# A change to a kernel

A Trainium2 kernel in Tile. Each change is traced through the code before it is run; then its result is given, and at the end why.

## The inputs

From the reference program:

~~~python
D_MODEL = 1024
BATCH = 1
SEQ = 512
DEPTH = 4
N_MIXERS = 3
N_A = (DEPTH + 2) // 3
N_B = (DEPTH + 1) // 3
N_C = DEPTH // 3
ROPE_THETA = 10000.0
RMS_EPS = 1e-6
NEG_INF = -1e30
ADA_INIT_STD = 0.02
MLA_HEADS = 8
MLA_NOPE = 128
MLA_ROPE = 64
MLA_V = 128
MLA_Q_LORA = 256
MLA_KV_LORA = 128
MLA_BLOCK_Q = 128
MLA_WIDTH = MLA_HEADS * MLA_V
MLA_IN = MLA_Q_LORA + MLA_KV_LORA + MLA_ROPE + MLA_WIDTH
SWA_HEADS = 16
SWA_KV_HEADS = 2
SWA_HEAD_DIM = 64
SWA_WINDOW = 128
SWA_BLOCK_Q = 128
SWA_WIDTH = SWA_HEADS * SWA_HEAD_DIM
SWA_KV_W = SWA_KV_HEADS * SWA_HEAD_DIM
SWA_IN = SWA_WIDTH + 2 * SWA_KV_W + SWA_WIDTH
NSA_HEADS = 16
NSA_KV_HEADS = 4
NSA_HEAD_DIM = 64
NSA_CMP_BLOCK = 32
NSA_CMP_STRIDE = 16
NSA_CMP_HIDDEN = 128
NSA_SEL_BLOCK = 64
NSA_N_SELECT = 16
NSA_WINDOW = 512
NSA_BLOCK_Q = 64
NSA_FORCE_BONUS = 1e4
NSA_WIDTH = NSA_HEADS * NSA_HEAD_DIM
NSA_KV_W = NSA_KV_HEADS * NSA_HEAD_DIM
NSA_IN = NSA_WIDTH + 6 * NSA_KV_W + 3 * NSA_HEADS + NSA_WIDTH
~~~

The reference program's inputs, by name, type and shape:

~~~text
x: float32 [1, 512, 1024]
c: float32 [1, 1024]
positions: int32 [1, 512]
norm_g: float32 [4, 1024]
ada_w: float32 [4, 1024, 3072]
ada_b: float32 [4, 3072]
mla_w_in: float32 [2, 1024, 1472]
mla_q_norm_g: float32 [2, 256]
mla_kv_norm_g: float32 [2, 128]
mla_w_q_b: float32 [2, 256, 1536]
mla_w_kv_b: float32 [2, 128, 2048]
mla_w_out: float32 [2, 1024, 1024]
swa_w_in: float32 [1, 1024, 2304]
swa_sinks: float32 [1, 16]
swa_w_out: float32 [1, 1024, 1024]
nsa_w_in: float32 [1, 1024, 3632]
nsa_cmp_pos: float32 [1, 32, 64]
nsa_w_cmp_k1: float32 [1, 2048, 128]
nsa_w_cmp_k2: float32 [1, 128, 64]
nsa_w_cmp_v1: float32 [1, 2048, 128]
nsa_w_cmp_v2: float32 [1, 128, 64]
nsa_w_out: float32 [1, 1024, 1024]
final_norm_g: float32 [1024]
~~~

## The kernel

This version passes the check below. Parts that the changes do not touch are left out, as marked.

~~~python
from collections import deque
from contextlib import ExitStack
import numpy as np
import concourse.bass as bass
import concourse.tile as tile
from concourse import mybir
F32 = mybir.dt.float32
F32R = mybir.dt.float32r
I32 = mybir.dt.int32
AF = mybir.ActivationFunctionType
OP = mybir.AluOpType
PSUM = bass.MemoryType.PSUM
DEPTH = 4
D = 1024
S = 512
P = 128
NT = S // P
KT = D // P
EPS = 1e-6
NEG = -1e30
MLA_IN = 1472
SWA_IN = 2304
NSA_IN = 3632
WB = 8
BANKS = ((2, 3, 2, 1), (2, 3, 2, 1), (2, 3, 2, 1))
RB = 5
PE_ADA = {0: 2}
ACT_K = (1, 3, 5, 6, 7)
INV_FREQ_BITS = [
# ... lines 30 to 33 left out
def _two_pi_parts():
    rest, parts = 6.283185307179586, []
    for bits in (7, 9, 9, 20):
        m, e = np.frexp(rest)
        q = np.ldexp(np.round(np.ldexp(m, bits)), int(e) - bits)
        parts.append(float(q))
        rest -= q
    return parts
def dr(ap, off, dims):
    return bass.AP(tensor=ap.tensor, offset=ap.offset + off, ap=[list(d) for d in dims])
class K:
    def __init__(self, ctx, tc, A, out, layers=DEPTH):
        self.ctx, self.tc, self.nc, self.A, self.out = ctx, tc, tc.nc, A, out
        self.layers = layers
        self.fill, self.mods = deque(), deque()
        self.run()
    def split_dve(self, hi, lo, src):
        self.nc.scalar.activation(hi, src, AF.Copy)
        self.nc.vector.tensor_sub(lo, src, hi.bitcast(F32))
    def mm3(self, out, ah, al, bh, bl, start, stop):
        mm = self.nc.tensor.matmul
        mm(out, ah, bh, start=start, stop=False, skip_group_check=True)
        mm(out, ah, bl, start=False, stop=False, skip_group_check=True)
        mm(out, al, bh, start=False, stop=stop, skip_group_check=True)
    def rsqrt(self, half, n, y):
        nc = self.nc
        nc.vector.tensor_scalar(y.bitcast(I32), half.bitcast(I32), -0.5, 1593268703.0 - 2.0 ** 31, op0=OP.mult, op1=OP.add)
        t = self.small.tile([P, n], F32, name="rs_t", tag=f"rs_t{n}")
        for _ in range(3):
            if n == 1:
                nc.vector.scalar_tensor_tensor(t, y, half, y, op0=OP.mult, op1=OP.mult)
                nc.vector.tensor_scalar(y, t, -1.5, y, op0=OP.add, op1=OP.mult)
            else:
                nc.vector.tensor_mul(t, y, y)
                nc.vector.tensor_mul(t, t, half)
                nc.vector.scalar_tensor_tensor(y, t, -1.5, y, op0=OP.add, op1=OP.mult)
    def wpiece(self, src, off, dims, shape, parts=None, into=None):
        nc = self.nc
        if into is None:
            wh = self.stream.tile([P] + shape, F32R, name="wh", tag="wh", bufs=WB)
            wl = self.stream.tile([P] + shape, F32R, name="wl", tag="wl", bufs=WB)
        else:
            wh, wl = into
        raw = self.stream.tile([P] + shape, F32, name="raw", tag="raw", bufs=RB)
        if parts is None:
            nc.sync.dma_start(raw, dr(src, off, dims))
        else:
            for view, o, d in parts(raw):
                nc.sync.dma_start(view, dr(src, o, d))
        nc.scalar.activation(wh, raw, AF.Copy)
        nc.gpsimd.tensor_sub(wl, raw, wh.bitcast(F32))
        return wh, wl
    def wchunk(self, src, ncol, c0, n, into=None):
        r = []
        nk = 512 // n
        for k0 in range(0, KT, nk):
            wh, wl = self.wpiece(src, k0 * P * ncol + c0, [[ncol, P], [P * ncol, nk], [1, n]], [nk, n],
                                 into=into and [t[:, k0:k0 + nk, :] for t in into])
            r += [(wh[:, k, :], wl[:, k, :]) for k in range(nk)]
        return r
    def pump(self, cost):
        self.credit += cost
        while self.fill and self.credit > 0:
            c, f = self.fill.popleft()
            f()
            self.credit -= c
    def pump_all(self):
        while self.fill:
            self.fill.popleft()[1]()
        self.credit = 0
    def mods_after(self, tile):
        self.condl = tile
        self.nc.vector.tensor_copy(tile[:, :KT], self.cond)
    def mod_steps(self, n):
        for _ in range(n):
            if self.mods:
                self.mods.popleft()()
    def proj_tm(self, i, w, n):
        ps = self.mmp.tile([P, 512], F32, name="mm")
        t = slice(i * P, (i + 1) * P)
        for k in range(KT):
            self.mm3(ps[:, :n], self.hTh[:, k, t], self.hTl[:, k, t], w[k][0], w[k][1], k == 0, k == KT - 1)
        return ps
    def transpose(self, out, in_):
        k = in_.shape[0]
        self.nc.tensor.transpose(out, in_, self.ident[:k, :k])
    def rope_parts(self, ps, H, i):
        nc = self.nc
        a = self.work.tile([P, H, 64], F32, name="rope_a", tag="rope_a", bufs=2)
        b = self.work.tile([P, H, 64], F32, name="rope_b", tag="rope_b", bufs=2)
        nc.vector.tensor_mul(a, ps, self.cos2[:, i, None, :].to_broadcast([P, H, 64]))
        for t in range(2):
            sn = self.sin2[:, i, None, t * 32:(t + 1) * 32].to_broadcast([P, H, 32])
            nc.vector.tensor_mul(b[:, :, t * 32:(t + 1) * 32], ps[:, :, (1 - t) * 32:(2 - t) * 32], sn)
        return a, b
    def rope(self, ps, H, i, out):
        a, b = self.rope_parts(ps, H, i)
        self.nc.gpsimd.tensor_add(out, a, b)
    def rope_twice(self, ps, H, i, out):
        a, b = self.rope_parts(ps, H, i)
        self.add_twice(out, a, b, H)
    def add_twice(self, out, a, b, H):
        self.nc.gpsimd.tensor_add(out, a[:, :, None, :].to_broadcast([P, H, 2, 64]),
                                  b[:, :, None, :].to_broadcast([P, H, 2, 64]))
    def consts(self, tmp):
        nc, A, cp = self.nc, self.A, self.const
        jp = tmp.tile([P, P], F32, name="jp")
        nc.gpsimd.iota(jp, pattern=[[1, P]], base=0, channel_multiplier=-1, allow_small_or_imprecise_dtypes=True)
        self.ident = cp.tile([P, P], F32, name="ident")
        nc.vector.tensor_scalar(self.ident, jp, 0.0, None, op0=OP.is_equal)
        self.ones = cp.tile([P, P], F32, name="ones")
        nc.vector.memset(self.ones, 1.0)
        self.mask = cp.tile([P, S], F32, name="mask")
        nc.vector.memset(self.mask, 0.0)
        nc.vector.tensor_scalar(self.mask[:, 384:], jp, 0.0, NEG, op0=OP.is_gt, op1=OP.mult)
        self.wmask = cp.tile([P, 256], F32, name="wmask")
        nc.vector.tensor_scalar(self.wmask[:, :128], jp, 0.0, NEG, op0=OP.is_le, op1=OP.mult)
        nc.vector.tensor_copy(self.wmask[:, 128:], self.mask[:, 384:])
        cq = tmp.tile([P, NT, 32], F32, name="cq")
        nc.gpsimd.iota(cq, pattern=[[P, NT], [-16, 32]], base=-31, channel_multiplier=1,
                       allow_small_or_imprecise_dtypes=True)
        self.cvalid = cp.tile([P, NT, 32], F32, name="cvalid")
        self.cmask = cp.tile([P, NT, 32], F32, name="cmask")
        nc.vector.tensor_scalar(self.cvalid, cq, 0.0, None, op0=OP.is_ge)
        nc.vector.tensor_scalar(self.cmask, cq, 0.0, NEG, op0=OP.is_lt, op1=OP.mult)
        cc = cp.tile([P, KT], F32, name="cc")
        nc.sync.dma_start(cc, dr(A["c"], 0, [[KT, P], [1, KT]]))
        th = cp.tile([P, KT], F32, name="c_th")
        self.cond = cp.tile([P, KT], F32, name="cond")
        nc.scalar.activation(th, cc, AF.Tanh, scale=0.5)
        nc.vector.scalar_tensor_tensor(self.cond, th, 1.0, cc, op0=OP.add, op1=OP.mult)
        nc.vector.tensor_scalar(self.cond, self.cond, 0.5, None, op0=OP.mult)
    def vectors(self, tmp):
        nc, A, cp = self.nc, self.A, self.const
        v1 = tmp.tile([P, P], F32, name="v1")
        nc.scalar.dma_start(v1[0:96, :], dr(A["ada_b"], 0, [[P, 96], [1, P]]))
        nc.scalar.dma_start(v1[96:128, :], dr(A["norm_g"], 0, [[P, 32], [1, P]]))
        v2 = tmp.tile([32, P], F32, name="v2")
# ... lines 172 to 175 left out
        ps = self.tpp.tile([P, 512], F32, name="tp")
        self.transpose(ps[:, :P], v1)
        self.transpose(ps[:, P:P + 32], v2)
        self.vec = cp.tile([P, 160], F32, name="vec")
        nc.vector.tensor_copy(self.vec, ps[:, :160])
    def angles(self):
        nc, A, cp = self.nc, self.A, self.const
        pi = cp.tile([P, NT], I32, name="pos_i")
        nc.sync.dma_start(pi, dr(A["positions"], 0, [[1, P], [P, NT]]))
        pf = cp.tile([P, NT], F32, name="pos_f")
        nc.vector.tensor_copy(pf, pi)
        fr = cp.tile([P, 32], F32, name="freq")
        nc.sync.dma_start(fr, dr(A["inv_freq"], 0, [[0, P], [1, 32]]))
        with self.tc.tile_pool(name="trig", bufs=1, reuse_waits="tile") as tp:
            r = tp.tile([P, NT, 32], F32, name="tr_r")
            q = tp.tile([P, NT, 32], F32, name="tr_q")
            qi = tp.tile([P, NT, 32], I32, name="tr_i")
# ... lines 193 to 201 left out
            a = tp.tile([P, NT, 32], F32, name="tr_a")
# ... lines 203 to 205 left out
            self.cos2 = cp.tile([P, NT, 64], F32, name="cos2")
            self.sin2 = cp.tile([P, NT, 64], F32, name="sin2")
# ... lines 208 to 212 left out
        self.negsink = cp.tile([P, 16], F32, name="negsink")
        nc.sync.dma_start(self.negsink, dr(A["swa_sinks"], 0, [[0, P], [1, 16]]))
        nc.vector.tensor_scalar(self.negsink, self.negsink, -1.0, None, op0=OP.mult)
    def ada_cols(self, l, third, k, ps):
        nc = self.nc
        col = l * 24 + third * 8 + k
        if (l, third) not in self.mod:
            self.mod[l, third] = self.adap.tile([P, KT], F32, name="ada_v", tag=f"ada_v{third}", bufs=3)
        n = ps.shape[1]
        v = self.mod[l, third][:, k:k + n]
        nc.vector.tensor_add(v, ps, self.vec[:, col:col + n])
        if third == 1:
            nc.vector.scalar_tensor_tensor(v, v, 1.0, self.vec[:, 96 + l * 8 + k:96 + l * 8 + k + n],
                                           op0=OP.add, op1=OP.mult)
    def queue_mods(self, *thirds):
        late = []
        for t in thirds:
            if t[0] < self.layers:
                loads, cols = self.ada_steps(*t)
                n = 4 if self.acc_bufs > 1 else 0
                self.mods += loads[:n] + late + loads[n:]
                late = [cols]
        self.mods += [lambda: None] * 2 + late
    def ada_steps(self, l, third, pool=False):
        nc, A = self.nc, self.A
        acc = []
        def load(k):
            def f():
                if third == 2 and k == 2:
                    self.g = self.adap.tile([P, D], F32, name="gbc", tag="gbc", bufs=1)
                    nc.sync.dma_start(self.g, dr(A["ada_b"], l * 3 * D + 2 * D, [[0, P], [1, D]]))
                if k == 0:
                    acc.append(self.adaw.tile([P, D], F32, name="ada_acc", tag="ada_acc", bufs=self.acc_bufs))
                for c in range(0, D, 512):
                    a = acc[0][:, c:c + 512]
                    w = self.adaw.tile([P, 512], F32, name="ada_w", tag="ada_w", bufs=3)
# ... lines 249 to 260 left out
        def rows():
            for c in range(0, D, 512):
                ps = self.sp.tile([P, 512], F32, name="s")
                nc.tensor.matmul(ps, self.ones, acc[0][:, c:c + 512], start=True, stop=True)
                nc.vector.tensor_add(self.g[:, c:c + 512], ps, self.g[:, c:c + 512])
        def cols():
            ps = self.sp.tile([P, 512], F32, name="s")
            for t in range(KT):
                nc.tensor.matmul(ps[:, t:t + 1], acc[0][:, t * P:(t + 1) * P], self.ones[:, 0:1],
                                 start=True, stop=True, skip_group_check=True)
            self.ada_cols(l, third, 0, ps[:, :KT])
        return [load(k) for k in range(KT)], rows if third == 2 else cols
    def mean_sq(self, x, n, pool):
        nc = self.nc
        junk = pool.tile([P, D], F32, name="sq_junk", tag="sq_junk", bufs=1)
        ss = self.small.tile([P, 1], F32, name="ss", tag="ss")
        nc.scalar.activation(junk[:, :n], x, AF.Square, accum_out=ss)
        nc.vector.tensor_scalar(ss, ss, 0.5 / n, 0.5 * EPS, op0=OP.mult, op1=OP.add)
        return ss
    def load_x(self, src, i, pool, eng=None):
        x = pool.tile([P, D], F32, name=f"x{i}")
        (eng or self.nc.scalar).dma_start(x, dr(src, i * P * D, [[D, P], [1, D]]))
        return x
    def part_sq(self, x, c, sq, pool):
        nc = self.nc
        junk = pool.tile([P, 256], F32, name="sq_junk", tag="sq_junk", bufs=1)
        nc.scalar.activation(junk, x[:, c * 256:(c + 1) * 256], AF.Square, accum_out=sq[:, c:c + 1])
        if c == 2:
            nc.vector.tensor_reduce(sq[:, 4:5], sq[:, 0:3], mybir.AxisListType.X, OP.add)
            nc.vector.tensor_scalar(sq[:, 4:5], sq[:, 4:5], 0.5 / D, 0.5 * EPS, op0=OP.mult, op1=OP.add)
        elif c == 3:
            nc.vector.tensor_scalar(sq[:, 5:6], sq[:, 3:4], 0.5 / D, sq[:, 4:5], op0=OP.mult, op1=OP.add)
    def norm_stats(self, x, sq, pool):
        rstd = self.small.tile([P, 1], F32, name="rstd", tag="rstd")
        self.rsqrt(sq[:, 5:6], 1, rstd)
        xn = pool.tile([P, D], F32, name="xn", tag="xn", bufs=2)
        self.nc.vector.tensor_scalar(xn, x, rstd, None, op0=OP.mult)
        return xn
    def norm_tile(self, l, i, x, sq, pool):
        nc = self.nc
        xn = self.norm_stats(x, sq, pool)
        hf = pool.tile([P, KT, P], F32, name="hf", tag="hf", bufs=2)
        t = slice(i * P, (i + 1) * P)
        for half in range(2):
            ps = self.tpp.tile([P, 512], F32, name="tp")
# ... lines 306 to 317 left out
    def new_sg(self):
        self.sg = self.sgp.tile([P, KT, S], F32, name="sg", tag="sg", bufs=1)
    def new_hT(self):
        self.side = "left" if self.side == "right" else "right"
        self.hpool = self.tc.alloc_tile_pool(name="hT", bufs=1, side=self.side, reuse_waits="tile")
        self.nhTh = self.hpool.tile([P, KT, S], F32R, name="hTh")
        self.nhTl = self.hpool.tile([P, KT, S], F32R, name="hTl")
    def gate_tile(self, src, ncol, c0, f, psum=None):
        nc = self.nc
        w = self.wchunk(src, ncol, c0 + f * P, P)
        ps = psum.tile([P, 512], F32, name="o") if psum else self.mmp.tile([P, 512], F32, name="mm")
        for k in range(KT):
            self.mm3(ps, w[k][0], w[k][1], self.hTh[:, k, :], self.hTl[:, k, :], k == 0, k == KT - 1)
        self.gate_done(ps, f)
    def gate_steps(self, src, ncol, c0, fs):
        for f in fs:
            w = self.wchunk(src, ncol, c0 + f * P, P)
            ps = self.mmp.tile([P, 512], F32, name="mm")
            for k in range(KT):
                for a, b in ((w[k][0], self.hTh), (w[k][0], self.hTl), (w[k][1], self.hTh)):
                    self.nc.tensor.matmul(ps, a, b[:, k, :], start=k == 0 and a is w[k][0] and b is self.hTh,
                                          stop=k == KT - 1 and a is w[k][1])
                    if k == KT - 1 and a is w[k][1]:
                        self.gate_done(ps, f)
                    yield
    def gate_done(self, ps, f):
        nc = self.nc
        th = self.work.tile([P, 512], F32, name="g_th", tag="g_th", bufs=1)
        nc.scalar.activation(th, ps, AF.Tanh, scale=0.5)
# ... lines 347 to 356 left out
    def gate_units(self, src, ncol, c0, fs, psum=None):
        return [(5.1, lambda f=f: self.gate_tile(src, ncol, c0, f, psum)) for f in fs]
    def out_proj(self, l, src):
# ... lines 360 to 364 left out
        ogp = self.tc.alloc_tile_pool(name="og", bufs=1, side=self.side, reuse_waits="tile")
        if not last:
            self.new_hT()
        with self.tc.tile_pool(name="norm", bufs=1, reuse_waits="tile") as np_, \
                self.tc.tile_pool(name="res", bufs=1, reuse_waits="tile") as op, \
                self.tc.tile_pool(name="adaw", bufs=1, reuse_waits="tile") as self.adaw:
# ... lines 371 to 373 left out
            for i in range(NT):
                t = slice(i * P, (i + 1) * P)
                oh = ogp.tile([P, KT, P], F32R, name=f"ogh{i}")
                ol = ogp.tile([P, KT, P], F32R, name=f"ogl{i}")
# ... lines 378 to 380 left out
            sq = [np_.tile([P, 6], F32, name=f"sq{i}") for i in range(NT)]
            w = [w1, self.wchunk(src, D, 256, 256)]
            sgw = self.sgp.tile([P, 2 * KT, 256], F32R, name="sgw", tag="sg", bufs=1)
            w.append(self.wchunk(src, D, 512, 256, into=(sgw[:, :KT], sgw[:, KT:])))
            w.append(self.wchunk(src, D, 768, 256, into=[op.tile([P, KT, 256], F32R, name=f"w3{h}") for h in "hl"]))
            ys = {}
            if last:
                gfin = np_.tile([P, D], F32, name="gfin")
                nc.scalar.dma_start(gfin, dr(self.A["final_norm_g"], 0, [[0, P], [1, D]]))
            def chunk(c, i):
                cs = slice(c * 256, (c + 1) * 256)
                ps = self.mmp.tile([P, 512], F32, name="mm") if c == 0 or (c + i) % 2 else self.op.tile([P, 512], F32, name="o")
# ... lines 393 to 395 left out
                t = op.tile([P, 256], F32, name="res", tag="res", bufs=3)
# ... lines 397 to 399 left out
                if last:
                    if c == 0:
                        ys[i] = np_.tile([P, D], F32, name=f"y{i}")
                    nc.gpsimd.tensor_mul(ys[i][:, cs], xs[i][:, cs], gfin[:, cs])
            for i in range(NT):
                chunk(0, i)
                if i == 0:
                    self.mods_after(op.tile([P, 256], F32, name="res", tag="res", bufs=3))
# ... lines 408 to 420 left out
    def final_tile(self, i, x, y, sq):
        nc, A = self.nc, self.A
        if self.layers < DEPTH:
            nc.sync.dma_start(dr(self.out, i * P * D, [[D, P], [1, D]]), x)
            return
        rstd = self.small.tile([P, 1], F32, name="rstd", tag="rstd")
        self.rsqrt(sq[:, 5:6], 1, rstd)
        n = 512
        nc.vector.tensor_scalar(y[:, :n], y[:, :n], rstd, None, op0=OP.mult)
        nc.sync.dma_start(dr(self.out, i * P * D, [[D, P], [1, n]]), y[:, :n])
        nc.scalar.activation(y[:, n:], y[:, n:], AF.Copy, scale=rstd)
        nc.scalar.dma_start(dr(self.out, i * P * D + n, [[D, P], [1, D - n]]), y[:, n:])
    def probs(self, s, L, mask, scale, init, p, gate=None, extra=None):
        nc = self.nc
        W = L + (1 if extra is not None else 0)
        nm = self.small.tile([P, 1], F32, name="negm", tag="negm")
        nc.vector.tensor_tensor_reduce(p[:, :L], s, mask, -scale, init, op0=OP.add, op1=OP.min, accum_out=nm)
        if extra is not None:
            nc.gpsimd.tensor_copy(p[:, L:W], extra)
        sm = self.small.tile([P, 1], F32, name="sume", tag="sume")
        nc.scalar.activation(p[:, :W], p[:, :W], AF.Exp, bias=nm, scale=-1.0, accum_out=sm)
        r = self.small.tile([P, 1], F32, name="rsum", tag="rsum")
        nc.vector.reciprocal(r, sm)
        nc.gpsimd.tensor_scalar(p[:, :L], p[:, :L], r, 0.5 if gate is None else gate, op0=OP.mult, op1=OP.mult)
    def heads_out(self, o, kt, i, ap):
# ... lines 446 to 448 left out
        oc = ap.tile([P, 2, P], F32, name="oc", tag="oc", bufs=2)
# ... lines 450 to 461 left out
    def q_heads(self, q, i, qs):
        nc = self.nc
        tp = self.tpp.tile([P, 512], F32, name="tp")
        for h in range(2):
            self.transpose(tp[:, h * P:(h + 1) * P], q[:, 2 * h:2 * h + 2].rearrange("p t d -> p (t d)"))
        t3 = tp[:, :256].rearrange("p (h q) -> p h q", h=2)
        d = qs.rearrange("p (a b) q -> p a b q", b=2)[:, :, :, i * P:(i + 1) * P]
        for b in range(2):
            hi, lo = slice(64 * b, 64 * b + 64), slice(64 - 64 * b, 128 - 64 * b)
            nc.scalar.activation(d[hi, :, b], t3[hi], AF.Copy)
            nc.vector.tensor_sub(d[lo, :, b], t3[hi], d[hi, :, b].bitcast(F32))
    def k_heads(self, kr, H, i, kh, kl):
        tp = self.tpp.tile([P, 512], F32, name="tp")
        for h in range(H):
            self.transpose(tp[:, h * P:(h + 1) * P], kr[:, h].rearrange("p t d -> p (t d)"))
        t3 = tp[:, :H * P].rearrange("p (h q) -> p h q", h=H)
        t = slice(i * P, (i + 1) * P)
        self.split_dve(kh[:, :, t], kl[:, :, t], t3)
    def p_transposed(self, blocks, ap):
        tp = self.tpp.tile([P, 512], F32, name="tp")
        for g, b in enumerate(blocks):
            self.transpose(tp[:, g * P:(g + 1) * P], b)
        ph = ap.tile([P, 512], F32R, name="pth", tag="pth", bufs=self.pt_bufs)
        pl = ap.tile([P, 512], F32R, name="ptl", tag="ptl", bufs=self.pt_bufs)
        self.split_dve(ph, pl, tp)
        return ph, pl
    def mla(self, l, j, first=None):
        nc, A, tc = self.nc, self.A, self.tc
        scale = 192.0 ** -0.5
        w_in = dr(A["mla_w_in"], j * D * MLA_IN, [[1, 1]])
# ... lines 492 to 494 left out
        ep = e_ctx.enter_context(tc.tile_pool(name="mla_e", bufs=1, reuse_waits="tile"))
        qnh = ep.tile([P, 2, S], F32R, name="qnh")
        qnl = ep.tile([P, 2, S], F32R, name="qnl")
        kvh = ep.tile([P, S], F32R, name="kvh")
        kvl = ep.tile([P, S], F32R, name="kvl")
        kph = ep.tile([P, 1, S], F32R, name="kph")
        kpl = ep.tile([P, 1, S], F32R, name="kpl")
        with tc.tile_pool(name="mla_a", bufs=1, side="right" if l else "left", reuse_waits="tile") as ap:
            ss = ap.tile([P, 8], F32, name="mss")
            lat = []
            w = None if first else self.wchunk(w_in, MLA_IN, 0, 448)
            for i in range(NT):
                ps = first[i] if first else self.proj_tm(i, w, 448)
                a = ap.tile([P, 448], F32, name=f"lat{i}")
# ... lines 509 to 513 left out
            for i in range(NT):
                a = lat[i]
                junk = ap.tile([P, 256], F32, name="ljunk", tag="ljunk", bufs=1)
# ... lines 517 to 520 left out
            rs = ap.tile([P, 8], F32, name="mrs")
# ... lines 522 to 525 left out
            for f in range(3):
                tp = self.tpp.tile([P, 512], F32, name="tp")
# ... lines 528 to 534 left out
            for i in range(NT):
                k1 = ap.tile([P, 1, 2, 64], F32, name="kpe", tag="kpe", bufs=2)
# ... lines 537 to 543 left out
        with tc.tile_pool(name="adaw", bufs=1, reuse_waits="tile") as self.adaw, \
                tc.tile_pool(name="mla_l", bufs=1, reuse_waits="tile") as ap:
            qpe, v, wg, heads = {}, {}, {}, {}
            def load_qpe(g4):
                qpe[g4] = self.wpiece(w_qb, g4 * 768 + 128, None, [2, 4, 64], parts=lambda raw: [
                    (raw[:, k], g4 * 768 + 128 + k * P * 1536, [[1536, P], [192, 4], [1, 64]]) for k in range(2)])
            def q_rot(g4, i):
                wq = qpe[g4]
                if i == 0:
                    qpe[g4, "qs"] = ap.tile([P, 4, S], F32R, name="qs", tag="qs", bufs=2)
                t = slice(i * P, (i + 1) * P)
                ps = self.mmp.tile([P, 512], F32, name="mm")
                for k in range(2):
                    self.mm3(ps[:, :256], qnh[:, k, t], qnl[:, k, t], wq[0][:, k].rearrange("p h d -> p (h d)"),
                             wq[1][:, k].rearrange("p h d -> p (h d)"), k == 0, k == 1)
                q1 = ap.tile([P, 4, 64], F32, name="qpe", tag="qpe", bufs=2)
                self.rope(ps[:, :256].rearrange("p (h d) -> p h d", d=64), 4, i, q1)
                self.q_heads(q1, i, qpe[g4, "qs"])
            def load_pair(g2):
                wg[g2] = (self.wpiece(w_kvb, g2 * 512, [[2048, P], [1, 512]], [2, 256]),
                          self.wpiece(w_qb, 0, None, [2, 2, 128], parts=lambda raw: [
                              (raw[:, k], g2 * 384 + k * P * 1536, [[1536, P], [192, 2], [1, 128]])
                              for k in range(2)]))
            def values(g2, i):
                if i == 0:
                    v[g2] = (ap.tile([P, NT, 256], F32R, name="vh", tag="vh", bufs=2),
                             ap.tile([P, NT, 256], F32R, name="vl", tag="vl", bufs=2))
                w = wg[g2][0]
                t = slice(i * P, (i + 1) * P)
                ps = self.mmp.tile([P, 512], F32, name="mm")
                self.mm3(ps[:, :256], kvh[:, t], kvl[:, t], w[0][:, :, 128:256], w[1][:, :, 128:256], True, True)
                self.split_dve(v[g2][0][:, i, :], v[g2][1][:, i, :], ps[:, :256])
            def head_qk(h):
                (kw, qw), hg = wg[h // 2], h % 2
                ps = self.mmp.tile([P, 512], F32, name="mm")
                for k in range(2):
                    self.mm3(ps, qw[0][:, k, hg], qw[1][:, k, hg], qnh[:, k, :], qnl[:, k, :], k == 0, k == 1)
                qh = ap.tile([P, S], F32R, name="qh", tag="qh", bufs=2)
                ql = ap.tile([P, S], F32R, name="ql", tag="ql", bufs=2)
                self.split_dve(qh, ql, ps)
                ps = self.mmp.tile([P, 512], F32, name="mm")
                self.mm3(ps, kw[0][:, hg, 0:128], kw[1][:, hg, 0:128], kvh, kvl, True, True)
                kh = ap.tile([P, S], F32R, name="khn", tag="khn", bufs=2)
                kl = ap.tile([P, S], F32R, name="kln", tag="kln", bufs=2)
# ... lines 588 to 616 left out
    def mla_head(self, ap, h, qk, kph, kpl, qs, vh, vl, scale):
# ... lines 618 to 620 left out
        o = self.op.tile([P, 512], F32, name="o")
        mm = nc.tensor.matmul
        for half in range(2):
            nb = 2 * half + 2
            pth = ap.tile([P, nb, 256], F32R, name="mpth", tag=f"mpth{half}", bufs=1)
            ptl = ap.tile([P, nb, 256], F32R, name="mptl", tag=f"mptl{half}", bufs=1)
            for ii in range(2):
                i = 2 * half + ii
                L = (i + 1) * P
                t = slice(i * P, (i + 1) * P)
                s = self.sp.tile([P, 512], F32, name="s")
# ... lines 632 to 636 left out
                p = ap.tile([P, S], F32, name="p", tag="p", bufs=4)
                self.probs(s[:, :L], L, self.mask[:, S - L:], scale, 3e38, p)
                tp = self.tpp.tile([P, 512], F32, name="tp")
# ... lines 640 to 659 left out
    def swa(self, l, j):
        nc, A, tc = self.nc, self.A, self.tc
        scale = 64.0 ** -0.5
        w_in = A["swa_w_in"]
        mm = nc.tensor.matmul
# ... lines 665 to 667 left out
        with tc.tile_pool(name="adaw", bufs=1, reuse_waits="tile") as self.adaw, \
                tc.tile_pool(name="swa_kq", bufs=1, side="right", reuse_waits="tile") as kp, \
                tc.tile_pool(name="swa", bufs=1, reuse_waits="tile") as ap:
            wk = self.wchunk(w_in, SWA_IN, 1024, 256)
            kh = kp.tile([P, 2, S], F32R, name="kh")
            kl = kp.tile([P, 2, S], F32R, name="kl")
            v2 = kp.tile([P, 2, NT, P], F32R, name="v2")
            wq, qs = {}, {}
            def keys(i):
                ps = self.proj_tm(i, wk, 256)
                kr = kp.tile([P, 2, 2, 64], F32, name="kr", tag="kr", bufs=2)
                self.rope_twice(ps[:, 0:128].rearrange("p (h d) -> p h d", d=64), 2, i, kr)
                self.k_heads(kr, 2, i, kh, kl)
                self.split_dve(v2[:, :, i, 0:64], v2[:, :, i, 64:128],
                               ps[:, 128:256].rearrange("p (g d) -> p g d", d=64))
            def queries(c, i):
                if i == 0:
                    wq[c] = self.wchunk(w_in, SWA_IN, c * 256, 256)
                    qs[c] = kp.tile([P, 4, S], F32R, name="qs", tag="qs", bufs=2)
                ps = self.proj_tm(i, wq[c], 256)
                q1 = kp.tile([P, 4, 64], F32, name="qr", tag="qr", bufs=2)
                self.rope(ps[:, :256].rearrange("p (h d) -> p h d", d=64), 4, i, q1)
                self.q_heads(q1, i, qs[c])
# ... lines 691 to 693 left out
            self.mods_after(kp.tile([P, 256], F32, name="kr", tag="kr", bufs=2))
# ... lines 695 to 697 left out
            def advance(n, ins):
                with tc.issue_after(ins.ins):
                    for _ in range(n):
                        next(late, None)
            for c in range(4):
# ... lines 703 to 707 left out
                for i in range(NT):
                    j0 = max(i - 1, 0)
                    L = (i + 1 - j0) * P
                    pp = []
                    for h in range(4):
                        s = self.sp.tile([P, 512], F32, name="s")
# ... lines 714 to 716 left out
                        p = ap.tile([P, 260], F32, name="pw", tag="pw", bufs=16)
# ... lines 718 to 722 left out
                    o = self.op.tile([P, 512], F32, name="o")
# ... lines 724 to 736 left out
    def nsa(self, l, j):
        nc, A, tc = self.nc, self.A, self.tc
        scale = 64.0 ** -0.5
        w_in = A["nsa_w_in"]
        mm = nc.tensor.matmul
        self.pt_bufs = 3
        stack = ExitStack()
        self.acc_bufs = 1
        self.adaw = stack.enter_context(tc.tile_pool(name="adaw", bufs=1, reuse_waits="tile"))
        self.queue_mods((l, 2), (l + 1, 0))
        qp = stack.enter_context(tc.tile_pool(name="nsa_q", bufs=1, reuse_waits="tile"))
        kc = qp.tile([P, 4, 64], F32R, name="kc")
        vcs = [qp.tile([P, 128], F32R, name=f"vc{g}") for g in range(4)]
        wk, wq, kv_, qs = {}, {}, {}, {}
        def keys(kv, i):
            if i == 0:
                wk[kv] = []
                for k0 in range(0, KT, 2):
                    wh, wl = self.wpiece(w_in, 0, None, [2, 256], parts=lambda raw: [
                        (raw[:, :, b * 64:(b + 1) * 64], k0 * P * NSA_IN + 1536 + b * 256 + kv * 64,
                         [[NSA_IN, P], [P * NSA_IN, 2], [1, 64]]) for b in range(4)])
                    wk[kv] += [(wh[:, k, :], wl[:, k, :]) for k in range(2)]
                kv_[kv] = (qp.tile([P, 2, S], F32R, name="khs", tag="khs", bufs=2),
                           qp.tile([P, 2, S], F32R, name="kls", tag="kls", bufs=2),
                           qp.tile([P, 2, NT, P], F32R, name="v2n", tag="v2n", bufs=2))
            kh, kl, v2 = kv_[kv]
            ps = self.proj_tm(i, wk[kv], 256)
            kr = qp.tile([P, 2, 2, 64], F32, name="krn", tag="krn", bufs=3)
            kp = ps[:, :256].rearrange("p (b t d) -> p b t d", b=2, d=64)
            self.rope_twice(kp[:, :, 0, :], 2, i, kr)
            self.k_heads(kr, 2, i, kh, kl)
            self.split_dve(v2[:, :, i, 0:64], v2[:, :, i, 64:128], kp[:, :, 1, :])
        def queries(kv, i):
            if i == 0:
                wq[kv] = self.wchunk(w_in, NSA_IN, kv * 256, 256)
                qs[kv] = qp.tile([P, 4, S], F32R, name="qs", tag="qs", bufs=2)
            ps = self.proj_tm(i, wq[kv], 256)
            q1 = qp.tile([P, 4, 64], F32, name="qr", tag="qr", bufs=2)
            self.rope(ps[:, :256].rearrange("p (h d) -> p h d", d=64), 4, i, q1)
            self.q_heads(q1, i, qs[kv])
        with tc.tile_pool(name="cmp", bufs=1, side="right", reuse_waits="tile") as ap:
            x2 = [self.cmp_start(ap) for _ in range(2)]
            wc = [self.wchunk(w_in, NSA_IN, 1024 + 256 * kv, 256) for kv in range(2)]
            for i in range(NT):
                for kv in range(2):
                    self.cmp_tokens(ap, i, wc[kv], x2[kv])
            w = self.wchunk(w_in, NSA_IN, 2560, P)
            ps = self.mmp.tile([P, 512], F32, name="mm")
            for k in range(KT):
                self.mm3(ps, w[k][0], w[k][1], self.hTh[:, k, :], self.hTl[:, k, :], k == 0, k == KT - 1)
            th = ap.tile([48, 512], F32, name="bgt")
            nc.scalar.activation(th, ps[:48], AF.Tanh, scale=0.5)
            tp = self.tpp.tile([P, 512], F32, name="tp")
            for i in range(NT):
                self.transpose(tp[:, i * 48:(i + 1) * 48], th[:, i * P:(i + 1) * P])
            gt = qp.tile([P, NT, 48], F32, name="bg")
            nc.vector.tensor_scalar(gt, tp[:, :192].rearrange("p (i c) -> p i c", i=NT), 0.25, 0.25,
                                    op0=OP.mult, op1=OP.add)
            for i in range(NT):
                keys(0, i)
            self.mods_after(qp.tile([P, 256], F32, name="krn", tag="krn", bufs=3))
            self.fill += [(2.6, lambda i=i: queries(0, i)) for i in range(NT)]
            self.fill += self.gate_units(w_in, NSA_IN, 2608, (0, 1))
            for kv in range(2):
                self.cmp_mlp(ap, kv, x2[kv], kc, vcs)
            self.pump_all()
        with tc.tile_pool(name="nsa", bufs=1, reuse_waits="tile") as ap:
            ptch = ap.tile([P, 512], F32R, name="ptch")
            ptcl = ap.tile([P, 512], F32R, name="ptcl")
# ... lines 806 to 808 left out
            def probs_of(kv):
                pcs[kv] = self.cmp_probs(ap, kc, qs[kv], kv, gt, scale)
            late = self.gate_steps(w_in, NSA_IN, 2608, (6, 7))
            def advance(n, ins):
                with tc.issue_after(ins.ins):
                    for _ in range(n):
                        next(late, None)
            probs_of(0)
            for kv in range(4):
                kh, kl, v2 = kv_[kv]
                if kv < 3:
                    self.fill += [(2.6, lambda i=i: queries(kv + 1, i)) for i in range(NT)]
                    self.fill += [(2.6, lambda i=i: keys(kv + 1, i)) for i in range(NT)]
                    self.fill.append((1.8, lambda: probs_of(kv + 1)))
                self.fill += self.gate_units(w_in, NSA_IN, 2608, [(2, 3), (4, 5), (), ()][kv])
                total = sum(a for a, _ in self.fill)
                for i in range(NT):
                    L = (i + 1) * P
                    t = slice(i * P, (i + 1) * P)
                    o = self.op.tile([P, 512], F32, name="o")
                    tp = self.tpp.tile([P, 512], F32, name="tp")
                    for h in range(4):
                        self.transpose(tp[:32, h * P:(h + 1) * P], pcs[kv][:, i, h, :])
                    self.split_dve(ptch[:32], ptcl[:32], tp[:32])
                    mm(o, vcs[kv], ptch, start=True, stop=False)
                    mm(o, vcs[kv], ptcl, start=False, stop=False)
                    for b in range(2):
                        pp = []
                        for h in range(4):
                            s = self.sp.tile([P, 512], F32, name="s")
                            mm(s[:, :L], qs[kv][:, h, t], kh[:, b, :L], start=True, stop=False)
                            last = mm(s[:, :L], qs[kv][:, h, t], kl[:, b, :L], start=False, stop=True)
                            p = ap.tile([P, S], F32, name="p", tag="p", bufs=8)
                            gc = (kv * 4 + h) * 3 + 1 + b
                            self.probs(s[:, :L], L, self.mask[:, S - L:], scale, 3e38, p, gate=gt[:, i, gc:gc + 1])
                            pp.append(p)
                        self.pump(total * (i + 1) / 20)
                        for jb in range(i + 1):
# ... lines 847 to 858 left out
    def cmp_start(self, ap):
        nc = self.nc
        pos = self.vec[:, 128:144]
        xh = ap.tile([P, 8, 4, 38], F32R, name="xh", tag="xh", bufs=2)
        xl = ap.tile([P, 8, 4, 38], F32R, name="xl", tag="xl", bufs=2)
        posh = ap.tile([P, 16], F32R, name="posh", tag="posh", bufs=2)
        posl = ap.tile([P, 16], F32, name="posl", tag="posl", bufs=2)
        self.split_dve(posh, posl, pos)
        for e in (1, 34, 36):
            nc.vector.memset(xh[:, :, :, e].bitcast(F32), 0.0)
            nc.vector.memset(xl[:, :, :, e].bitcast(F32), 0.0)
        for e, lp in ((0, 0), (35, 8)):
            nc.vector.tensor_copy(xh[:, :, :, e], pos[:, lp:lp + 8, None].to_broadcast([P, 8, 4]))
            nc.vector.tensor_copy(xl[:, :, :, e], posl[:, lp:lp + 8, None].to_broadcast([P, 8, 4]))
        return xh, xl
    def cmp_tokens(self, ap, i, w, x2):
        nc = self.nc
        ps = self.proj_tm(i, w, 256)
        xt = ap.tile([P, 4, 2, 64], F32, name="xt", tag="xt", bufs=2)
        nc.scalar.activation(xt, ps[:, :256].rearrange("p (g d) -> p g d", d=64)[:, :, None, :]
                             .to_broadcast([P, 4, 2, 64]), AF.Copy)
        tp = self.tpp.tile([P, 512], F32, name="tp")
        for g in range(4):
            self.transpose(tp[:, g * P:(g + 1) * P], xt[:, g].rearrange("p t d -> p (t d)"))
        t5 = tp.rearrange("p (g n l r) -> p l g n r", g=4, n=8, l=8)
        for r in range(2):
            rows = slice(64 * r, 64 * r + 64)
            hi, lo = (x[rows, :, :, 2 + 8 * i:10 + 8 * i] for x in x2)
            self.split_dve(hi, lo, t5[rows, :, :, :, r])
    def cmp_mlp(self, ap, kv, x2, kc, vcs):
        nc, A = self.nc, self.A
        name = "kv"[kv]
        xh, xl = x2
        ps = self.mmp.tile([P, 512], F32, name="mm")
        pv = ps[:, :144].rearrange("p (g n) -> p g n", n=36)
        for lp in range(16):
            if lp % 4 == 0:
                self.pump(2.6)
                self.mod_steps(1)
                w1 = self.wpiece(A[f"nsa_w_cmp_{name}1"], lp * P * P, [[P, P], [P * P, 4], [1, P]], [4, P])
            a, b = (0, 0) if lp < 8 else (3, 2)
            mh, ml = xh[:, lp % 8, :, a:a + 34], xl[:, lp % 8, :, a:a + 34]
            self.mm3(pv[:, :, b:b + 34], w1[0][:, lp % 4], w1[1][:, lp % 4], mh, ml, lp == 0, lp == 15)
        w2h, w2l = self.wpiece(A[f"nsa_w_cmp_{name}2"], 0, [[64, P], [0, 2], [1, 64]], [2, 64])
        bias = ap.tile([P, 1], F32, name="cbias", tag="cbias", bufs=2)
        nc.vector.tensor_copy(bias, pv[:, 0, 0:1])
        nc.vector.tensor_add(bias, pv[:, 0, 34:35], bias)
        hid = ap.tile([P, 4, 32], F32, name="hid", tag="hid", bufs=2)
        nc.vector.memset(hid, 0.0)
        nc.vector.tensor_scalar(hid[:, :, 0:31], pv[:, :, 2:33], bias, None, op0=OP.add)
        th = ap.tile([P, 4, 32], F32, name="hth", tag="hth", bufs=2)
        nc.scalar.activation(th, hid, AF.Tanh, scale=0.5)
        nc.vector.scalar_tensor_tensor(hid, th, 1.0, hid, op0=OP.add, op1=OP.mult)
        hh = ap.tile([P, 4, 32], F32R, name="hh", tag="hh", bufs=2)
        hl = ap.tile([P, 4, 32], F32R, name="hl", tag="hl", bufs=2)
        nc.scalar.activation(hh, hid, AF.Copy, scale=0.5)
        nc.vector.scalar_tensor_tensor(hl, hid, 0.5, hh.bitcast(F32), op0=OP.mult, op1=OP.subtract)
        ps = self.mmp.tile([P, 512], F32, name="mm")
        hh, hl = hh.rearrange("p g n -> p (g n)"), hl.rearrange("p g n -> p (g n)")
        if kv == 0:
            self.mm3(ps[:, :128], w2h.rearrange("p a d -> p (a d)"), w2l.rearrange("p a d -> p (a d)"), hh, hl,
                     True, True)
            p4 = ps[:, :128].rearrange("p (g n) -> p g n", n=32)
            self.split_dve(kc[:, :, 0:32], kc[:, :, 32:64], p4)
        else:
            self.mm3(ps[:, :64], hh, hl, w2h[:, 0, :], w2l[:, 0, :], True, True)
            for g in range(4):
                vc = vcs[g]
                nc.vector.memset(vc.bitcast(F32), 0.0)
                vt = ap.tile([32, 64], F32, name="vt", tag="vt", bufs=2)
                nc.scalar.activation(vt, ps[g * 32:(g + 1) * 32, :64], AF.Copy)
                self.split_dve(vc[0:32, 0:64], vc[0:32, 64:128], vt)
    def cmp_probs(self, ap, cm, qs, kv, gt, scale):
        nc = self.nc
        mm = nc.tensor.matmul
        pc = ap.tile([P, 4, 4, 32], F32, name="pc", tag="pc", bufs=2)
        for a in range(2):
            s = self.sp.tile([P, 512], F32, name="s")
# ... lines 937 to 950 left out
        m = self.small.tile([P, 16], F32, name="cm_m", tag="cm_m")
# ... lines 952 to 957 left out
        sm = self.small.tile([P, 16], F32, name="cm_s", tag="cm_s")
# ... lines 959 to 966 left out
    def run(self):
        tc, ctx = self.tc, self.ctx
        self.mod = {}
        self.acc_bufs = 2
        pool = lambda name, bufs=1, **k: ctx.enter_context(tc.tile_pool(name=name, bufs=bufs, **k))
        self.const = pool("const")
        self.xd = pool("xd", space=bass.MemoryType.DRAM).tile([S, D], F32, name="xd")
        self.small = pool("small", 8)
        self.work = pool("work")
        self.adap = pool("ada")
        self.stream = pool("stream")
        self.sgp = pool("sg")
        self.psum = None
        self.banks(2, 2, 2, 2)
        self.new_sg()
        self.credit = 0
        self.gated, self.stored = set(), []
        first = self.start()
        self.condl = self.cond
        self.queue_mods((0, 2, True), (1, 0, True))
        for l in range(self.layers):
            self.hTh, self.hTl = self.nhTh, self.nhTl
            if l == 0:
                self.gated = {0}
            else:
                self.gated = set()
            self.stored = []
            kind, j = l % 3, l // 3
            if l:
                self.new_sg()
                self.banks(*BANKS[kind])
            if kind == 0:
                self.mla(l, j, first if l == 0 else None)
            elif kind == 1:
                self.swa(l, j)
            else:
                self.nsa(l, j)
        self.psum.close()
    def banks(self, *n):
        if self.psum:
            self.psum.close()
        self.psum = ExitStack()
        self.mmp, self.tpp, self.sp, self.op = (
            self.psum.enter_context(self.tc.tile_pool(name=name, bufs=k, space=PSUM, reuse_waits="tile"))
            for name, k in zip(("mmp", "tpp", "sp", "op"), n))
    def start(self):
        nc, A, tc = self.nc, self.A, self.tc
        self.side = "left"
        self.new_hT()
        self.hTh, self.hTl = self.nhTh, self.nhTl
        with tc.tile_pool(name="first", bufs=1, reuse_waits="tile") as ap:
# ... lines 1018 to 1020 left out
            for x in xs:
                ss = self.mean_sq(x, D, ap)
                rstd = self.small.tile([P, 1], F32, name="rstd", tag="rstd")
                self.rsqrt(ss, 1, rstd)
                nc.vector.tensor_scalar(x, x, rstd, None, op0=OP.mult)
            ps = [p.tile([P, 512], F32, name=n) for p, n in ((self.sp, "s"), (self.op, "o")) for _ in range(2)]
            gate = self.mmp.tile([P, 512], F32, name="mm")
            wts = {}
            def prep(k):
                aw = ap.tile([P, KT, 2, P], F32, name="aw", tag="aw", bufs=5)
# ... lines 1031 to 1036 left out
                mp = self.mmp.tile([P, 512], F32, name="mm")
                on_pe = PE_ADA.get(k, 0)
                if on_pe < 2:
                    acc = ap.tile([P, 2, P], F32, name="facc", tag="facc", bufs=4)[:, on_pe:]
                    nc.vector.tensor_scalar(acc, aw[:, 0, on_pe:], self.cond[:, 0:1], None, op0=OP.mult)
                    for r in range(1, KT):
                        nc.vector.scalar_tensor_tensor(acc, aw[:, r, on_pe:], self.cond[:, r:r + 1], acc,
                                                       op0=OP.mult, op1=OP.add)
                for t in range(2):
                    if t < on_pe:
                        for r in range(KT):
                            nc.tensor.matmul(mp[:, t:t + 1], aw[:, r, t], self.cond[:, r:r + 1], start=r == 0,
                                             stop=r == KT - 1, skip_group_check=True)
                    else:
                        nc.tensor.matmul(mp[:, t:t + 1], acc[:, t - on_pe], self.ones[:, 0:1], start=True, stop=True,
                                         skip_group_check=True)
                for t in range(2):
                    self.ada_cols(0, t, k, mp[:, t:t + 1])
                tp = self.tpp.tile([P, 512], F32, name="tp")
                for i in range(NT):
                    self.transpose(tp[:, i * P:(i + 1) * P], xs[i][:, k * P:(k + 1) * P])
                hf = ap.tile([P, S], F32, name="fhf", tag="fhf", bufs=2)
                nc.scalar.activation(hf, tp, AF.Identity, scale=self.mod[0, 1][:, k:k + 1],
                                     bias=self.mod[0, 0][:, k:k + 1])
                nc.scalar.activation(self.nhTh[:, k, :], hf, AF.Copy)
                nc.gpsimd.tensor_sub(self.nhTl[:, k, :], hf, self.nhTh[:, k, :].bitcast(F32))
            prep(0)
            for k in range(KT):
# ... lines 1065 to 1069 left out
                for i in range(NT):
                    t = slice(i * P, (i + 1) * P)
                    self.mm3(ps[i][:, :448], self.nhTh[:, k, t], self.nhTl[:, k, t], wh, wl, k == 0, k == KT - 1)
                self.mm3(gate, gh[:, k % 4], gl[:, k % 4], self.nhTh[:, k, :], self.nhTl[:, k, :], k == 0, k == KT - 1)
            self.gate_done(gate, 0)
        return ps
NAMES = ["x", "c", "positions", "norm_g", "ada_w", "ada_b", "mla_w_in", "mla_q_norm_g", "mla_kv_norm_g",
         "mla_w_q_b", "mla_w_kv_b", "mla_w_out", "swa_w_in", "swa_sinks", "swa_w_out", "nsa_w_in", "nsa_cmp_pos",
         "nsa_w_cmp_k1", "nsa_w_cmp_k2", "nsa_w_cmp_v1", "nsa_w_cmp_v2", "nsa_w_out", "final_norm_g"]
def build(nc, tc, A, out, layers=DEPTH):
    with ExitStack() as ctx:
        K(ctx, tc, A, out, layers)
def kernel(**inputs):
    import concourse.bacc as bacc
    from concourse.bass_utils import run_bass_kernel_spmd
    nc = bacc.Bacc("TRN2", target_bir_lowering=False, num_devices=1)
    arrays, A = {}, {}
    for name in NAMES:
        a = np.ascontiguousarray(inputs[name])
        arrays[name] = a
        A[name] = nc.dram_tensor(name, a.shape, mybir.dt.from_np(a.dtype), kind="ExternalInput").ap()
    inv = np.array(INV_FREQ_BITS, np.uint32).view(np.float32).reshape(1, 32)
    arrays["inv_freq"] = inv
    A["inv_freq"] = nc.dram_tensor("inv_freq", inv.shape, F32, kind="ExternalInput").ap()
    out = nc.dram_tensor("out", (1, S, D), F32, kind="ExternalOutput").ap()
    with tile.TileContext(nc, schedule_with_timeline_sim=True) as tc:
# ... lines 1096 to 1098 left out
~~~

## The check

Each version is built for the chip and then run in the instruction-level simulator with its race detector on. The run must end, and the outputs must be finite and agree with the reference within bounds. A version can fail by a data race, a semaphore race, a deadlock, NaN or inf, wrong values, a read of memory that it has not written, or a refusal by the build. The simulator fills memory that was never written with NaN and refuses most reads of bytes that still belong to an earlier tile. Tile gives a tile its slot at its first write; tiles of one tag take their slots in the order in which the code first writes them, while other ready work may be reordered; a deadlock over slots is found when the kernel is built.

## Change 1, to the kernel above

~~~diff
--- before.py
+++ after.py
@@ -42,9 +42,10 @@
 def dr(ap, off, dims):
     return bass.AP(tensor=ap.tensor, offset=ap.offset + off, ap=[list(d) for d in dims])
 class K:
-    def __init__(self, ctx, tc, A, out, layers=DEPTH):
+    def __init__(self, ctx, tc, A, out, layers=DEPTH, dump=None):
         self.ctx, self.tc, self.nc, self.A, self.out = ctx, tc, tc.nc, A, out
         self.layers = layers
+        self.dump = dump
         self.fill, self.mods = deque(), deque()
         self.run()
     def split_dve(self, hi, lo, src):
@@ -776,22 +777,20 @@
             self.q_heads(q1, i, qs[kv])
         with tc.tile_pool(name="cmp", bufs=1, side="right", reuse_waits="tile") as ap:
             x2 = [self.cmp_start(ap) for _ in range(2)]
-            wc = [self.wchunk(w_in, NSA_IN, 1024 + 256 * kv, 256) for kv in range(2)]
-            for i in range(NT):
-                for kv in range(2):
-                    self.cmp_tokens(ap, i, wc[kv], x2[kv])
-            w = self.wchunk(w_in, NSA_IN, 2560, P)
-            ps = self.mmp.tile([P, 512], F32, name="mm")
+            wc = [self.wchunk(w_in, NSA_IN, 1024, 256), []]
             for k in range(KT):
-                self.mm3(ps, w[k][0], w[k][1], self.hTh[:, k, :], self.hTl[:, k, :], k == 0, k == KT - 1)
-            th = ap.tile([48, 512], F32, name="bgt")
-            nc.scalar.activation(th, ps[:48], AF.Tanh, scale=0.5)
-            tp = self.tpp.tile([P, 512], F32, name="tp")
-            for i in range(NT):
-                self.transpose(tp[:, i * 48:(i + 1) * 48], th[:, i * P:(i + 1) * P])
+                wc[1].append(self.wpiece(w_in, 0, None, [304], parts=lambda raw: [
+                    (raw[:, c:c + n], k * P * NSA_IN + o, [[NSA_IN, P], [1, n]])
+                    for c, n, o in ((0, 256, 1280), (256, 48, 2560))]))
+            bgt = ap.tile([P, NT, 48], F32, name="bgt")
+            for kv in range(2):
+                for i in range(NT):
+                    ps = self.proj_tm(i, wc[kv], 304 if kv else 256)
+                    self.cmp_tokens(ap, i, ps, x2[kv])
+                    if kv:
+                        nc.scalar.activation(bgt[:, i], ps[:, 256:304], AF.Tanh, scale=0.5)
             gt = qp.tile([P, NT, 48], F32, name="bg")
-            nc.vector.tensor_scalar(gt, tp[:, :192].rearrange("p (i c) -> p i c", i=NT), 0.25, 0.25,
-                                    op0=OP.mult, op1=OP.add)
+            nc.vector.tensor_scalar(gt, bgt, 0.25, 0.25, op0=OP.mult, op1=OP.add)
             for i in range(NT):
                 keys(0, i)
             self.mods_after(qp.tile([P, 256], F32, name="krn", tag="krn", bufs=3))
@@ -871,9 +870,8 @@
             nc.vector.tensor_copy(xh[:, :, :, e], pos[:, lp:lp + 8, None].to_broadcast([P, 8, 4]))
             nc.vector.tensor_copy(xl[:, :, :, e], posl[:, lp:lp + 8, None].to_broadcast([P, 8, 4]))
         return xh, xl
-    def cmp_tokens(self, ap, i, w, x2):
-        nc = self.nc
-        ps = self.proj_tm(i, w, 256)
+    def cmp_tokens(self, ap, i, ps, x2):
+        nc = self.nc
         xt = ap.tile([P, 4, 2, 64], F32, name="xt", tag="xt", bufs=2)
         nc.scalar.activation(xt, ps[:, :256].rearrange("p (g d) -> p g d", d=64)[:, :, None, :]
                              .to_broadcast([P, 4, 2, 64]), AF.Copy)
@@ -1092,7 +1090,8 @@
     arrays["inv_freq"] = inv
     A["inv_freq"] = nc.dram_tensor("inv_freq", inv.shape, F32, kind="ExternalInput").ap()
     out = nc.dram_tensor("out", (1, S, D), F32, kind="ExternalOutput").ap()
-    with tile.TileContext(nc, schedule_with_timeline_sim=True) as tc:
+    with tile.TileContext(nc) as tc:
         build(nc, tc, A, out)
     r = run_bass_kernel_spmd(nc, [arrays], core_ids=[0])
     return r.results[0]["out"]
+TLS=True
~~~

### Trace

1. Hunks in order.
- `__init__` gains `dump=None` and stores `self.dump`. No buffer is touched.
- `nsa`, cmp block, weights: `wc[1]` changes from four `[2, 256]` pieces to eight `[304]` pieces. This touches stream tags `wh`, `wl` (8 slots each) and `raw` (5).
- Same block, loops: `kv` is now outermost, `proj_tm` is called here with n = 256 or 304, and `bgt` becomes `[P, NT, 48]`. The separate gate projection, its `mm` tile, its `tp` tile and four transposes go.
- `gt` is computed from `bgt` in SBUF instead of PSUM.
- `cmp_tokens` takes `ps` in place of `w`.
- `TileContext(nc)` loses `schedule_with_timeline_sim=True`, and a module constant `TLS=True` appears.

2. `dump`: `K(ctx, tc, A, out, layers)` passes five positional arguments and the new one defaults to None. Nothing printed reads `self.dump`. The name `TLS` is not read in the printed lines either. Both are inert there.

3. Weight columns. NSA_WIDTH is 1024 and NSA_KV_W is 256. The first chunk is 1024..1279 and the second is 1280..1535. The branch gates start at 1024 + 6*256 = 2560 and are 48 wide. The new parts are `((0, 256, 1280), (256, 48, 2560))`, so raw columns 0..255 hold the second chunk and 256..303 hold the gates. For k = 0 the offsets are 1280 and 2560. For k = 3 they are 384*3632 + 1280 and + 2560; for k = 7, 896*3632 + the same. The last read column is 2607 < 3632 and the last row is 1023, so both are in bounds. The lambda captures `k`, but `wpiece` calls `parts(raw)` at once inside the same trip, so late binding does no harm.

4. Shapes through `wpiece`. `[P] + [304]` gives `[128, 304]`, and the views `raw[:, c:c + n]` match `[[NSA_IN, P], [1, n]]`. Two DMAs write 256 + 48 = 304 columns, so `nc.scalar.activation(wh, raw, AF.Copy)` reads no unwritten byte. The tile needs 1216 bytes in a slot that other pieces size at 2048. `wpiece` returns `(wh, wl)`, and `proj_tm` uses `w[k][0]` directly as `[128, 304]` for k = 0..7. There are eight entries, as it needs.

5. Matmul legality. The output `ps[:, :304]` takes 1216 bytes of a 2048-byte bank. The Trainium skill's PSUM page limits a matmul output to one bank, 512 fp32 columns, and 304 fits. Start is set only on the first matmul at k = 0 and covers all 304 columns, so both the 256 token columns and the 48 gate columns accumulate in one group. No second group opens in that bank.

6. Slots of `wh`/`wl`. Pieces 1..4 are `wc[0]` and 5..12 are `wc[1]`; all twelve are written in code order ahead of any `proj_tm`. Eight slots exist. Do pieces 9..12 close a cycle? Piece 9's first write is the ACT copy into `wh`, which needs piece 1 released. Piece 1 is last read by `proj_tm(3, wc[0], 256)`, its k = 0 and rows of i = 3. Those matmuls read `hTh`, `hTl` and pieces 1..4 only; none reads piece 9.

7. The rest of that chain must also be free. The four kv = 0 projections use two `mm` banks, so i = 2 needs i = 0's bank, released by the `xt` copy on ACT. That copy stands after piece 9's copy in code, on the same engine. It writes another tag (`xt`), and it is ready once `ps` is; ready work may be ordered ahead of a first write that lacks a slot. The `xt` slots (2) are freed by transposes into `tp`, whose slots (3) are freed by `split_dve` into `x2`. None of these needs a stream slot.

8. `raw` has five slots. Pieces 9..12 may sit loaded in four of them while they wait for `wh`. Could kv = 0 need one more raw? Raws 1..4 come first in the tag order and are released by their own ACT and GpSimd reads, which have slots. Raws 5..8 convert into slots 5..8. The kv = 0 work needs none after raw 4. The GpSimd subtraction for `wl` 9 waits on the same release and blocks no reader of pieces 1..4.

9. After i = 3 of kv = 0, pieces 1..4 go free, 9..12 are written, and `proj_tm(0, wc[1], 304)` can finish k = 4..7. For kv = 1, i = 0 starts on pieces 5..8 and holds one `mm` bank meanwhile; kv = 0's projections come earlier in the `mm` order, so that bank cannot be taken from them. Then `keys(0, 0)` writes pieces 13..16 after kv = 1 releases 5..8. In every tag except the stream ones, kv = 0 precedes kv = 1, so no cycle appears.

10. `cmp_tokens`. Its body reads `ps[:, :256]`, which both widths write. `self.proj_tm` is gone from it and its only printed callers pass `ps`. For kv = 0, i = 0..3 it fills `x2[0]` columns 2..9, 10..17, 18..25, 26..33; kv = 1 does the same on `x2[1]`. Exchanging the loops changes no destination. Both pairs were made by `cmp_start` with two buffers per tag, and neither is replaced.

11. Gates. Before, `ps[:48]` held gates by token and four transposes made `[128, 48]` per i. Now `ps[:, 256:304]` has tokens of tile i on partitions and gates on the free axis: the same array. `nc.scalar.activation(bgt[:, i], ps[:, 256:304], AF.Tanh, scale=0.5)` runs for i = 0..3 with `kv` = 1, filling all of `bgt` before the `gt` read. The start is byte 1024 of the bank, aligned to four. `gt` = 0.25*tanh + 0.25, unchanged. The input is now SBUF fp32 for VectorE, which is legal, with one tensor input. `bgt` takes 768 bytes per partition against 2048 before.

12. Neighbours. The ACT reads of `ps` (`xt`, then the tanh) both precede the bank's release, since a release depends on all accessors. The removed block took its `mm` and `tp` tiles and their waits with it; no printed line names `th` or that `tp` afterwards in this scope.

13. The context flag. Dropping `schedule_with_timeline_sim` changes how instructions are ordered, not which dependencies are recorded. `issue_after` edges still hold in `advance`, and they bind the PE engine to an earlier matmul. Could another order meet a slot cycle elsewhere? The deciding parts of `swa`, `nsa` and `mla` are partly left out, so this stays a residual risk. Printed first writes follow code order in each tag whichever ordering is used.

14. Weighing. Values, bounds and shapes all close. The riskiest new access is the write of `wh` pieces 9..12 ahead, in code, of the reads that free their slots. It closes on `ps = self.proj_tm(i, wc[kv], 304 if kv else 256)` with kv outermost, because the kv = 0 trips need only pieces 1..4. The remaining doubt is a slot deadlock at build, from that inversion or from the altered scheduling. The forecast is a pass.

Verdict before the run: it passes the check (chance of passing: 77 in 100).

### Result

The version passed the check.

## Why change 1 passed

A near version deadlocked:

~~~text
DeadlockException: Deadlock detected!
Tile wh_6864 (needed by I-6869, InstActivation from kernel.py::84) is waiting for a slot of tag 'wh' (without tag= or offset=, a tile's tag is its name) of pool 'stream' (bufs=8); all of that tag's slots are held by wh_6812, wh_6818, wh_6824, wh_6830, wh_6836, wh_6843, wh_6850, wh_6857.
Tile raw_7198 (needed by I-7199, InstDMACopy from kernel.py::83) is waiting for a slot of tag 'raw' (without tag= or offset=, a tile's tag is its name) of pool 'stream' (bufs=5); all of that tag's slots are held by raw_6866, raw_6873, raw_6880, raw_6887, raw_7189.
[cut]
~~~

From that version to this one:

~~~diff
--- before.py
+++ after.py
@@ -784,6 +784,6 @@
                     for c, n, o in ((0, 256, 1280), (256, 48, 2560))]))
             bgt = ap.tile([P, NT, 48], F32, name="bgt")
-            for i in range(NT):
-                for kv in range(2):
+            for kv in range(2):
+                for i in range(NT):
                     ps = self.proj_tm(i, wc[kv], 304 if kv else 256)
                     self.cmp_tokens(ap, i, ps, x2[kv])
~~~

It could most easily have broken on the `wh` slots. `wc[0]` is four pieces and `wc[1]` is now eight, against `WB = 8`, so the ninth piece needs one of the first four released. Those are last read by `proj_tm(3, wc[0], ...)`.

With `for kv in range(2)` outermost, all four kv = 0 projections precede any kv = 1 tile in the `mm` order (two slots). They need only pieces 1 to 4, so piece 1 is released.

The near version had `for i in range(NT)` outermost. Its second `mm` tile, i = 0 with kv = 1, cannot finish without pieces 9 to 12. The fourth (i = 1, kv = 1) either waits for a slot or takes the one the third frees and then cannot finish either, and the fifth (i = 2, kv = 0) is first written after the fourth, so kv = 0 never reaches i = 3.

The message shows the ninth piece, `wh_6864`, waiting on eight holders: four ids 6 apart (`wc[0]`), then four at the 7-spacing of two-DMA pieces. `raw_6866` to `raw_6887` are the raws of pieces 9 to 12; `raw_7189` and `raw_7198` are likely the first `keys` weights. The `mm` link is likely, as the message does not print it.

The kernel before had 4 + 4 = 8 pieces, exactly the slots. The rule comes from Tile's stated slot order and the message.

On a chip. No chip run of this version is shown, and a pass in the simulator leaves that open.

The trace in hindsight. One detail is false: step 6 puts piece 1's last read at k = 0 of `proj_tm(3, wc[0], 256)`, but with n = 256 `nk` is 2, so piece 1 holds k = 0 and 1 and is last read at k = 1. The conclusion is unchanged. Steps 6 and 7 decided it: twelve pieces against eight slots, with piece 1 freed by kv = 0 trips that read only pieces 1 to 4. Step 9 adds the `mm` order that the near version inverted. Step 7 relies on the `xt` copy being ordered ahead of piece 9's waiting copy on ACT, which the stated scheduling rule allows and the build confirms. Step 13 left open a deadlock elsewhere after the scheduling flag was dropped, resting on left-out lines of `swa`, `nsa` and `mla`; the pass settles that for this build.

To carry over. When a change makes the weights written ahead of their readers take more streamed pieces than there are slots, find the last reader of the oldest piece and check that nothing before it, in any tag's first-write order, needs a piece still waiting for a slot.
